# Model stack of fox attention, feed-forward, Mamba and sb attention

A Trainium2 kernel in Tile, and a series of changes to it. Each change is traced through the code, then its result is given.

The kernel takes one sequence of 512 positions and width 1024 through four sections, `fox`, `ffn`, `mamba` and `sb`, each of which first adds its weight units to one shared plan and later runs its steps. The plan is walked in order: `load` fetches a unit or a `Sums` entry into a `raw` tile with at most `NRAW` outstanding, and each unit that is not `whole` is split into high and low parts for three-term matmuls, while each `Sums` entry adds one scaled row block to a `bc` accumulator that becomes a modulation vector in `self.mods`. `run` interleaves lists of steps and calls `pump` after each step, so that loading and splitting proceed beside the matmuls. PSUM tiles come from one pool under the tags `pa` and `ps`; a section's output projection keeps two tiles per block of 128 rows in `out.pss` until the boundary or `end` reads them. Tile derives the semaphores from tile accesses and gives each tile a slot at its first write.

## The inputs

The reference program's inputs, by name, type and shape:

~~~text
x: float32 [1, 512, 1024]
c: float32 [1, 1024]
w_in: float32 [1, 1024, 2568]
b_f: float32 [1, 8]
conv_w: float32 [1, 31, 512]
conv_b: float32 [1, 512]
conv_ln_g: float32 [1, 512]
conv_ln_b: float32 [1, 512]
w_o: float32 [1, 1024, 1024]
w_ffn_in: float32 [1, 1024, 5632]
w_ffn_out: float32 [1, 2816, 1024]
mix_pre_g: float32 [1, 1024]
mix_post_g: float32 [1, 1024]
ffn_pre_g: float32 [1, 1024]
ffn_post_g: float32 [1, 1024]
ada_w: float32 [1, 1024, 6144]
ada_b: float32 [1, 6144]
c_2: float32 [1, 1024]
ada_w_2: float32 [2, 1024, 3072]
ada_b_2: float32 [2, 3072]
norm_g_2: float32 [2, 1024]
m_in_w_2: float32 [1, 1024, 5152]
m_conv_w_2: float32 [1, 4, 3072]
m_conv_b_2: float32 [1, 3072]
m_dt_bias_2: float32 [1, 32]
m_a_log_2: float32 [1, 32]
m_d_2: float32 [1, 32]
m_norm_g_2: float32 [1, 2048]
m_out_w_2: float32 [1, 2048, 1024]
kv_ada_w_2: float32 [1024, 2048]
kv_ada_b_2: float32 [2048]
kv_norm_g_2: float32 [1024]
kv_w_2: float32 [1024, 2048]
sb_in_w_2: float32 [1, 1024, 2048]
sb_out_w_2: float32 [1, 1024, 1024]
final_g_2: float32 [1024]
~~~

## The kernel

This version passes the check below. Parts that the changes do not touch are left out, as marked.

~~~python
from contextlib import ExitStack, nullcontext
from itertools import zip_longest
import concourse.bass as bass
import concourse.tile as tile
from concourse import mybir
from concourse._compat import with_exitstack
F32 = mybir.dt.float32
F32R = mybir.dt.float32r
I32 = mybir.dt.int32
BF16 = mybir.dt.bfloat16
AF = mybir.ActivationFunctionType
ALU = mybir.AluOpType
AX = mybir.AxisListType
P = 128
S = 512
D = 1024
NT = S // P
KD = D // P
EPS = 1e-6
NEG = -1.0e30
NRAW = 4
NRING = 4
DMA_STEPS = (5, 12)
LAG = 2
LO = {"conv": (1, 3), "fox": (1, 2), "ffn": (0, 1), "mamba": (0, 1), "sb": (0, 1), "start": (2, 3)}
PRIO = {
# ... lines 27 to 42 left out
RATE = (1, 2, 2, 4)
WARM = (5, 1, 1, 1, 4, 0, 6, 5)
AHEAD = 11
BOUNDARY = ("m0 a0 b0 m1 m2 a1 c0 n0 e0 c1 a2 r0 n1 f0 e1 r1 m3 c2 a3 n2 p0 e2 f1 c3 n3 e3 r2 l0 f2 p1 l1 r3 p2 "
# ... lines 47 to 70 left out
    def steps(self, ts, ks, ahead=0):
        def step(t, hf, i):
            b = self.b
            if t not in self.pss:
                self.pss[t] = [b.psum("pa" if t < 2 else "ps") for _ in range(2)]
            while self.nsplit <= i:
                with b.prio("osplit"):
                    self.split(self.nsplit)
            wh, wl = b.take(self.units[i])
            if self.nsplit <= min(ks[-1] + ahead, self.n - 1):
                with b.prio("osplit"):
                    self.split(self.nsplit)
            sp, j = self.sp[i // 2], i % 2
            tb, cs = slice(t * P, (t + 1) * P), slice(hf * 512, hf * 512 + 512)
            b.mm3(self.pss[t][hf], sp[:, j, tb], sp[:, 2 + j, tb], wh[:, 0, cs], wl[:, 0, cs], i == 0, i == self.n - 1)
            if t == NT - 1 and hf == 1:
                b.drop(self.units[i])
        for t in ts:
            self.next[t] = ks[-1] + 1
        return [lambda t=t, hf=hf, i=i: step(t, hf, i) for t in ts for hf in (0, 1) for i in ks]
    def last(self, t):
        return self.steps([t], range(self.next[t], self.n))
# ... lines 93 to 97 left out
class Body:
    def __init__(self, ctx, tc, A, out):
        self.tc, self.nc, self.A, self.out = tc, tc.nc, A, out
        pool = lambda name, bufs, **kw: ctx.enter_context(tc.tile_pool(name=name, bufs=bufs, **kw))
# ... lines 102 to 122 left out
    def order(self, i, prev):
        self.tc.add_manual_dep(i, prev.name, mybir.DependencyInfo(
            mybir.DependencyClass.NoSync, mybir.DependencyReason.DATA), reason="order")
    def wait(self, i, prev):
        self.tc.add_manual_dep(i, prev.name, mybir.DependencyInfo(
# ... lines 128 to 141 left out
    def run(self, *lists):
        order = [((i + 0.5) / len(l), n, f) for n, l in enumerate(lists) for i, f in enumerate(l)]
        for _, _, f in sorted(order, key=lambda o: o[:2]):
            f()
            self.pump()
    def prio(self, name):
        n = PRIO.get(self.stage + "." + name, PRIO.get(name, 0))
        return self.tc.high_priority(n) if n else nullcontext()
    def at(self, name, steps):
        def f(step):
            with self.prio(name):
                step()
        return [lambda step=step: f(step) for step in steps]
# ... lines 155 to 165 left out
    def psum(self, tag="ps"):
        return self.ps.tile([P, 512], F32, tag=tag, name=self.nm(tag))
    def w512(self, dt=F32):
        return self.wk.tile([P, 512], dt, tag="w512", name=self.nm("w"))
    def big(self, dt=F32):
        return self.lp.tile([P, 4, 512], dt, tag="big", name=self.nm("b"))
    def small(self, n=1):
        t = self.sm.tile([P, 8], F32, tag="sm", name=self.nm("sm"))
        return t[:, 0:n]
# ... lines 175 to 181 left out
    def load(self, upto=None):
        while self.nload < (len(self.plan) if upto is None else upto) and self.nraw < NRAW:
            u = self.plan[self.nload]
            t = self.rawp.tile([P, 1024], F32, tag="raw", name=self.nm("raw"))
            u.raw = t[:, : u.nk * u.nc]
            with self.prio("load"):
                self.nc.sync.dma_start(u.raw.rearrange("p (k c) -> p k c", k=u.nk), u.src)
            u.at = self.clock
            self.nload += 1
            self.nraw += 1
    def split(self, u):
# ... lines 193 to 195 left out
        if u.whole:
            w = self.whip.tile([P, 1024], F32, tag="whi", name=self.nm("whi"))
# ... lines 198 to 204 left out
        else:
            hi = self.whip.tile([P, 1024], F32R, tag="whi", name=self.nm("whi"))
            lo = self.wlop.tile([P, 1024], F32R, tag="wlo", name=self.nm("wlo"))
# ... lines 208 to 232 left out
    def pump(self):
# ... lines 234 to 241 left out
        if self.nsplit < len(self.plan):
            u = self.plan[self.nsplit]
            if self.clock >= u.at + DMA_STEPS[isinstance(u, Sums)] and self.advance():
                self.load()
    def after(self, n, f):
# ... lines 247 to 261 left out
    def proj_f(self, w, c0, ncol, act, evac):
        steps = []
        for u0 in range(0, ncol, 256):
            un = min(256, ncol - u0)
            kk = 4 if un > 128 else KD
            units = [self.add(Unit(w, k0, kk, c0 + u0, un)) for k0 in range(0, KD, kk)]
            for j0 in range(0, un, P):
                box = []
                def step(k, j0=j0, m=min(P, un - j0), kk=kk, un=un, u0=u0, units=units, box=box):
                    if k == 0:
                        box.append(self.psum("pa"))
                    wh, wl = self.take(units[k // kk])
                    a = act()
                    self.mm3(box[0][:m, :], wh[:, k % kk, j0 : j0 + m], wl[:, k % kk, j0 : j0 + m],
                             a[0][k // 4][:, k % 4, :], a[1][k // 4][:, k % 4, :], k == 0, k == KD - 1)
                    if j0 + m == un and k % kk == kk - 1:
                        self.drop(units[k // kk])
                    if k == KD - 1:
                        with self.prio("evac"):
                            evac((u0 + j0) // P, box[0])
                steps += [lambda k=k, f=step: f(k) for k in range(KD)]
        return steps
    def proj_32(self, w, c0, act, bias, evac):
        nc = self.nc
        u = self.add(Unit(w, 0, KD, c0, 32, whole=True))
        box = []
        def step(k0):
            if k0 == 0:
                box.append(self.psum("pa"))
            w, _ = self.take(u)
            a = act()
            for j in range(2):
                for k in range(k0, k0 + 4):
                    o = 32 * (k - k0)
                    nc.tensor.matmul(box[0][o : o + 32, :], lhsT=w[:, k, :], rhs=a[j][k // 4][:, k % 4, :].bitcast(F32),
                                     start=k0 + j == 0, stop=k0 + j == 5)
            if k0 == 4:
                self.drop(u)
        def out():
            x = self.w512()
            nc.scalar.activation(x, box[0], AF.Identity, bias=bias())
            ps = self.psum()
            for c in range(NT):
                nc.tensor.transpose(ps[:, c * P : (c + 1) * P], x[:, c * P : (c + 1) * P], self.ident)
            evac(ps.rearrange("p (c k n) -> p c n k", c=NT, k=4))
        return [lambda: step(0), lambda: step(4)], out
    def proj_t(self, w, c0, act, evac, first=False):
        units = [self.add(Unit(w, k0, 2, c0, 512, big=first and k0 < 4)) for k0 in range(0, KD, 2)]
        pss = {}
        def step(t, k):
            if k == 0:
                pss[t] = self.psum("pa")
            a = act()
            wh, wl = self.take(units[k // 2])
            tb = slice(t * P, (t + 1) * P)
            self.mm3(pss[t], a[0][k // 4][:, k % 4, tb], a[1][k // 4][:, k % 4, tb], wh[:, k % 2, :], wl[:, k % 2, :],
                     k == 0, k == KD - 1)
            if t == NT - 1 and k % 2 == 1:
                self.drop(units[k // 2])
            if k == KD - 1:
                if first:
                    self.late.append(lambda: evac(t, pss[t]))
                else:
                    with self.prio("evac_t"):
                        evac(t, pss[t])
        if first:
            return [[lambda t=t, k=k: step(t, k) for k in range(KD)] for t in range(NT)]
        return [lambda t=t, k=k + i: step(t, k) for k in range(0, KD, 2) for t in range(NT) for i in (0, 1)]
    def consts(self):
        nc, cp = self.nc, self.cp
        t = lambda sh, dt, n: cp.tile(sh, dt, name=n, tag=n)
# ... lines 333 to 366 left out
    def rows_to_cols(self, rows, name):
        nc = self.nc
        n = sum(r.shape[0] for r in rows)
        st = self.w512()
        o = 0
        for r in rows:
            nc.sync.dma_start(st[o : o + r.shape[0], 0:P], r)
            o += r.shape[0]
        c = self.cp.tile([P, n], F32, name=name, tag=name)
        def f(ps=None):
            ps = self.psum() if ps is None else ps
            nc.tensor.transpose(ps[:, :n], st[:n, 0:P], self.ident[:n, :n])
            nc.vector.tensor_copy(c, ps[:, :n])
        return c, f
    def bcast_row(self, row):
        t = self.bp.tile([P, D], F32, tag="bc", name=self.nm("bc"))
        self.nc.sync.dma_start(t, row.partition_broadcast(P))
        return t
# ... lines 385 to 389 left out
    def ada_sums(self, w, c0, c, fin):
        nc = self.nc
        box = {}
        def step(k):
            def f(raw):
                if k == 0:
                    self.summing = True
                    box["a"] = self.bp.tile([P, D], F32, tag="bc", name=self.nm("acc"))
                acc, ck = box["a"], c[:, k : k + 1]
                if k == 0:
                    nc.vector.tensor_scalar(acc, raw, ck, None, ALU.mult)
                else:
                    nc.vector.scalar_tensor_tensor(acc, raw, ck, acc, ALU.mult, ALU.add)
                if k == KD - 1:
                    self.after(16, lambda: fin(acc))
            return f
        return [Sums(w, k, c0, step(k)) for k in range(KD)]
    def ada_cols(self, w, c0, c, bias, gain, name):
        nc = self.nc
        def fin(acc):
            ps = self.psum()
            with self.prio("colsum"):
                for j in range(KD):
                    self.colsum(ps[:, j : j + 1], [acc[:, j * P : (j + 1) * P]])
            g = self.cp.tile([P, KD], F32, name=name, tag=name)
            b = self.v[bias]
            if gain is None:
                nc.vector.tensor_tensor(g, ps[:, :KD], b, ALU.add)
            else:
                nc.vector.scalar_tensor_tensor(g, ps[:, :KD], 1.0, b, ALU.add, ALU.add)
                nc.vector.tensor_tensor(g, g, self.v[gain], ALU.mult)
            self.mods[name] = g
            self.summing = False
        return self.ada_sums(w, c0, c, fin)
    def ada_row(self, w, c0, brow, grow, c, name):
        nc = self.nc
        def fin(acc):
            b = [self.w512() for _ in range(2)]
            if grow is not None:
                G = self.bcast_row(grow)
            for hf in range(2):
                nc.sync.dma_start(b[hf][0:1, :], brow[:, hf * 512 : hf * 512 + 512])
            def bias():
                for hf in range(2):
                    hs = slice(hf * 512, hf * 512 + 512)
                    nc.vector.tensor_tensor(acc[0:1, hs], acc[0:1, hs], b[hf][0:1, :], ALU.add)
            def row():
                ps, s = self.psum()[:, :256], self.w512()[:, :256]
                with self.prio("colsum"):
                    for j in range(4):
                        nc.tensor.matmul(ps[32 * j : 32 * j + 32, :], lhsT=self.ones[:, 0:32],
                                         rhs=acc[:, j * 256 : j * 256 + 256], start=True, stop=True)
                nc.scalar.copy(s, ps)
                d = self.dram.tile([4, 256], F32, name="row_" + name, tag="row_" + name)
                self.after(4, lambda: nc.sync.dma_start(d, s.rearrange("(j r) c -> j r c", j=4)[:, 0, :]))
                self.after(12, lambda: nc.sync.dma_start(acc, d.rearrange("j c -> (j c)").unsqueeze(0).partition_broadcast(P)))
                self.after(24, done)
            def done():
                if grow is not None:
                    nc.gpsimd.tensor_tensor(G, acc, G, ALU.mult)
                self.mods[name] = acc if grow is None else G
                self.summing = False
            self.after(8, bias)
            self.after(16, row)
        return self.ada_sums(w, c0, c, fin)
    def squares(self, src, scale, dst):
        junk = self.junkp.tile([P, 512], BF16, tag="junk", name=self.nm("junk"))
# ... lines 457 to 488 left out
    def new_h(self):
        return [[self.big(F32R) for _ in range(2)] for _ in range(2)]
    def block(self, t, pss, gate, norm, mod=None, h=None, keep=None):
        nc = self.nc
        x = self.x[:, t, :]
# ... lines 494 to 496 left out
        def a():
            for hf in range(2):
                if norm:
                    ss.append(self.small())
                    self.squares(pss()[hf], 1.0 / 32.0, ss[hf])
                ys.append(self.w512())
                nc.vector.tensor_tensor(ys[hf], pss()[hf], gate()[:, hs[hf]], ALU.mult)
        def b():
            rs[0] = self.small()
            return self.rstd2(*ss, rs[0]) if norm else []
        def c():
            s2 = [self.small(), self.small()]
            for hf in range(2):
                if norm:
                    nc.vector.scalar_tensor_tensor(x[:, hs[hf]], ys[hf], rs[0], x[:, hs[hf]], ALU.mult, ALU.add)
                else:
# ... lines 513 to 531 left out
        def f():
            G, Sh = (self.mods[n] for n in mod)
            y = [v.rearrange("p (k c) -> p k c", k=4) for v in xn]
            for k in range(4):
                for i in range(2):
                    g, s = G[:, 4 * i + k : 4 * i + k + 1], Sh[:, 4 * i + k : 4 * i + k + 1]
                    if i == 0:
                        nc.vector.tensor_scalar(y[i][:, k, :], pt[i][:, k, :], g, s, ALU.mult, ALU.add)
                    else:
                        nc.scalar.activation(y[i][:, k, :], pt[i][:, k, :], AF.Identity, scale=g, bias=s)
                if k == 3:
                    for i in range(2):
                        hi, lo = h()[0][i][:, :, tb], h()[1][i][:, :, tb]
                        nc.scalar.copy(hi, y[i])
                        nc.gpsimd.tensor_tensor(lo, y[i], hi.bitcast(F32), ALU.subtract)
            if keep is not None:
                for i in range(2):
                    (nc.scalar.copy, nc.vector.tensor_copy)[i](keep()[i][:, :, tb], pt[i])
        return dict(a=a, b=b, c=c, d=d, e=e, r=r, f=f)
    def boundary(self, out, gate, norm, mod, h, first, keep=None):
        nc = self.nc
        st = [self.block(t, lambda t=t: out.pss[t], gate, norm, mod, h, keep) for t in range(NT)]
        nc.scalar.activation(self.small(), self.ones[:, 0:1], AF.Sqrt, scale=0.0)
        for s in BOUNDARY.split():
# ... lines 556 to 603 left out
    def qk(self, ps, qs, ks, kx, t, mask, extra=None):
        nc = self.nc
        N = (t + 1) * P
# ... lines 607 to 616 left out
    def pv(self, Ps, v, c0, done, tag="pa"):
        nc = self.nc
        box, pts, copies = {}, {}, {}
        def trans(s, e):
            N = S - s * P
# ... lines 622 to 651 left out
    def fox(self):
# ... lines 653 to 661 left out
        c3 = self.proj_f(w, 1544, P, act, keep("val"))
        self.sums = (self.ada_cols(A["ada_w"][0], 4 * D, self.c1, "bG2", "gG2", "G2")
                     + self.ada_cols(A["ada_w"][0], 3 * D, self.c1, "bS2", None, "S2")
                     + self.ada_row(A["ada_w"][0], 2 * D, A["ada_b"][:, 2 * D : 3 * D], A["mix_post_g"], self.c1, "g1"))
        v = []
        pv = self.proj_t(w, 1024, act, lambda t, ps: nc.scalar.copy(v[0][:, t, :], ps))
        lf = []
        def ef(ps):
# ... lines 670 to 672 left out
            L = self.log1p_exp(f, 32)
# ... lines 674 to 676 left out
        X, Y, Q = [], [], []
        for i in range(4):
# ... lines 679 to 684 left out
            def ek(j, ps, i=i):
                for e in (0, 1):
                    self.stack_k(X[-1][:, 2:4, :], Y[0][:, 2 * (i % 2) : 2 * (i % 2) + 2, :], ps, e)
            self.rate = RATE[i]
            Q.append((self.proj_f(w, i * P, P, act, eq), self.proj_f(w, 512 + i * P, P, act, ek)))
        self.rate = 1
        y, at = [], []
        out = Out(self, A["w_o"][0], [4, 5, 6, 7, 0, 1, 2, 3],
                  lambda k: at[0][:, k, :] if k < 4 else y[0][:, k - 4, :], big=range(4))
        assert not self.sums
        yield
        def sigmoid(gate):
            sg = self.w512()
            nc.scalar.activation(sg, gate, AF.Sigmoid)
            return sg
        ud = [self.dram.tile([P, S + 4], F32, name=f"u{ct}", tag=f"u{ct}") for ct in range(4)]
# ... lines 701 to 792 left out
        self.run(Q[0][1][4:])
        at.append(self.big())
        pr = {}
        def scores(i):
            pr[i] = Ps, rs, ri = self.probs(), self.small(8), self.small(8)
            def step(t, e):
                N = (t + 1) * P
# ... lines 800 to 810 left out
        def attend(i, tag="pa"):
            def done(ps):
                row = self.psum()
                for t in range(NT):
                    for e in (0, 1):
                        nc.tensor.matmul(row[64 * e : 64 * e + 64, t * P : (t + 1) * P], rhs=self.ident,
                                         lhsT=pr[i][2][:, 2 * t + e : 2 * t + e + 1].to_broadcast([P, 64]),
                                         start=True, stop=True)
                R = self.w512()
                nc.scalar.copy(R, row)
                nc.vector.tensor_tensor(at[0][:, i, :], ps, R, ALU.mult)
            return self.pv(lambda: pr[i][0], v[0], i * P, done, tag)
        main = [q for i in range(1, 4) for q in Q[i]]
# ... lines 824 to 833 left out
        def square(ct):
# ... lines 835 to 838 left out
            if ct == 3:
                nc.gpsimd.tensor_tensor(sq, box["sq", 1], sq, ALU.add)
        def factor():
            ps, m = self.psum(), self.small(4)
            with self.prio("colsum"):
# ... lines 844 to 850 left out
        def scale(ct):
            (nc.vector, nc.gpsimd)[ct % 2].tensor_tensor(yc[:, ct, :], yc[:, ct, :], box["r"], ALU.mult)
            nc.scalar.activation(yc[:, ct, :], yc[:, ct, :], AF.Silu, scale=self.v_ln_g[:, ct : ct + 1],
                                 bias=self.v_ln_b[:, ct : ct + 1])
        ln = [mean] + [lambda ct=ct: square(ct) for ct in range(4)] + [factor]
        ln += [lambda ct=ct: scale(ct) for ct in range(4)]
        idle = [lambda: None]
        for i in range(3):
            self.run(main[2 * i], self.at("attend", attend(i - 1)) if i else self.at("ln", ln[:6]))
            self.run(main[2 * i + 1], self.at("scores", scores(i)) + idle, self.at("ln", ln[6:]) if i == 0 else [])
        self.run(out.steps((0, 1), (0, 1)), self.at("attend_last", attend(2, "ps")))
        self.run(out.steps((0, 1), (2, 3)), self.at("scores_last", scores(3)) + idle)
        self.run(out.steps((0, 1), (4, 5)), self.at("attend_last", attend(3, "ps")))
        self.run(out.steps((2, 3), range(4)))
        self.h = self.new_h()
        self.boundary(out, lambda: self.mods["g1"], True, ("G2", "S2"), act, self.first["ffn"])
    def ffn(self):
        nc, A = self.nc, self.A
        w = A["w_ffn_in"][0]
        a2, kw = A["ada_w_2"], A["kv_ada_w_2"]
        F = 2816
        g, gt, box = [], {}, {}
        act = lambda: self.h
        def egt(t, ps):
            gt[t] = self.w512()
            nc.scalar.activation(gt[t], ps, AF.Silu)
        def eut(t, ps):
            nc.vector.tensor_tensor(gt[t], ps, gt[t], ALU.mult)
            pt = self.psum()
            for j in range(4):
                nc.tensor.transpose(pt[:, j * P : (j + 1) * P], gt[t][:, j * P : (j + 1) * P], self.ident)
            nc.scalar.copy(g[0][:, :, t * P : (t + 1) * P], pt.rearrange("p (j c) -> p j c", j=4))
        self.first["ffn"] = self.proj_t(w, 0, act, egt, first=True)
        self.sums = (self.ada_row(A["ada_w"][0], 5 * D, A["ada_b"][:, 5 * D : 6 * D], A["ffn_post_g"], self.c1, "g2")
                     + self.ada_cols(a2[0], D, self.c2, "bGm", "gGm", "Gm")
                     + self.ada_cols(a2[0], 0, self.c2, "bSm", None, "Sm")
                     + self.ada_cols(kw, D, self.c2, "bGk", "gGk", "Gk")
                     + self.ada_cols(kw, 0, self.c2, "bSk", None, "Sk")
                     + self.ada_cols(a2[1], D, self.c2, "bGs", "gGs", "Gs")
                     + self.ada_cols(a2[1], 0, self.c2, "bSs", None, "Ss"))
        ut = self.proj_t(w, F, act, eut)
        main = []
        for u0 in range(512, F, 256):
            self.rate = 1 if u0 < 2048 else 2
            gs = {}
            def eg(j, ps, gs=gs):
                gs[j] = self.w512()
                nc.scalar.activation(gs[j], ps, AF.Silu)
            def eu(j, ps, gs=gs, u0=u0):
                i = u0 // P + j
                if i // 4 == len(g):
                    g.append(self.big())
                nc.vector.tensor_tensor(g[i // 4][:, i % 4, :], ps, gs[j], ALU.mult)
            main += self.proj_f(w, u0, 256, act, eg) + self.proj_f(w, F + u0, 256, act, eu)
        self.rate = 1
        out = Out(self, A["w_ffn_out"][0], list(range(F // P)), lambda k: g[k // 4][:, k % 4, :])
        assert not self.sums
        yield
        self.stage = "ffn"
        g.append(self.big())
        self.run(ut)
        self.run(main)
        self.run(out.rest(0))
        self.h = self.new_h()
        self.boundary(out, lambda: self.mods["g2"], True, ("Gm", "Sm"), act, self.first["mamba"])
    def mamba(self):
        nc, A = self.nc, self.A
        cp = self.cp
        T = lambda sh, n, dt=F32: cp.tile(sh, dt, tag=n, name=n)
        w = A["m_in_w_2"][0]
        act = lambda: self.h
        got, z, xsT, BC, yT = {}, {}, {}, [], []
        mw, mb = lambda: self.m_conv_w, lambda: self.v_mconv_b
        def ez(g):
            def f(t, ps):
                if t == 0:
                    z[g] = self.big()
                nc.scalar.activation(z[g][:, t, :], ps, AF.Silu)
            return f
        def conv(idx, dst):
            def f(j, ps):
                i = idx + j
                cv = self.w512()
                nc.scalar.activation(cv, ps, AF.Identity, scale=mw()[:, 72 + i : 73 + i], bias=mb()[:, i : i + 1])
                for d in (1, 2, 3):
                    m = (3 - d) * 24 + i
                    nc.vector.scalar_tensor_tensor(cv[:, d:], ps[:, : S - d], mw()[:, m : m + 1], cv[:, d:],
                                                   ALU.mult, ALU.add)
                nc.scalar.activation(dst(j), cv, AF.Silu)
            return f
        def dst(g):
            def f(j):
                if j == 0:
                    xsT[g] = self.big()
                return xsT[g][:, j, :]
            return f
        def pxbc(g):
            return (self.proj_f(w, 4096 + g * P, P, act, conv(16 + g, lambda j: BC[0][:, 2 * (g % 2), :]))
                    + self.proj_f(w, 4608 + g * P, P, act, conv(20 + g, lambda j: BC[0][:, 2 * (g % 2) + 1, :]))
                    + self.proj_f(w, 2048 + g * 512, 512, act, conv(4 * g, dst(g))))
        self.first["mamba"] = self.proj_t(w, 0, act, ez(0), first=True)
        QT = []
        def edt(ps):
            qt = self.w512().rearrange("p (n k) -> p n k", n=4)
            QT.append(qt)
            dt = self.w512()[:, :P]
            nc.vector.tensor_reduce(dt.rearrange("p (c n) -> p c n", c=NT), ps, AX.X, ALU.add)
            L = self.log1p_exp(dt, P)
            nc.scalar.activation(an, an, AF.Exp)
            nc.vector.scalar_tensor_tensor(qt[:, 0, :], dt, 0.0, L, ALU.max, ALU.add)
        pdt, dt1 = self.proj_32(w, 5120, act, lambda: self.dt_bias, edt)
        a2 = A["ada_w_2"]
        self.sums = self.ada_row(a2[0], 2 * D, A["ada_b_2"][0:1, 2 * D :], None, self.c2, "gm")
        main = [pxbc(0)]
        for g in range(1, 4):
            main.append((self.proj_t(w, (g - 1) * 512, act, ez(g - 1)) if g > 1 else []) + pxbc(g))
        main.append(self.proj_t(w, 3 * 512, act, ez(3)))
        out = Out(self, A["m_out_w_2"][0], list(range(16)), lambda k: yT[k // 4][:, k % 4, :])
        assert not self.sums
        yield
        self.stage = "mamba"
        BC.append(self.big())
        self.run(pdt)
        cum = self.w512()[:32, :]
        cumd = self.dram.tile([1, 32 * S], F32, name="cumd", tag="cumd")
        an = self.w512()[:, :32]
        nc.sync.dma_start(an, A["m_a_log_2"][0:1, :].partition_broadcast(P))
        dec = T([P, P], "dec")
        def dt2():
            a = self.w512()[:, :P]
            v4 = lambda ap: ap.rearrange("p (c k) -> p c k", c=NT)
            nc.vector.scalar_tensor_tensor(v4(a), v4(QT[0][:, 0, :]), -1.0,
                                           an.unsqueeze(1).to_broadcast([P, NT, 32]), ALU.mult, ALU.mult)
            ps = self.psum()
            nc.tensor.matmul(ps[:, 0:P], lhsT=self.U, rhs=a, start=True, stop=True)
            nc.tensor.matmul(ps[:, P : 2 * P], lhsT=self.ones, rhs=a, start=True, stop=True)
            nc.scalar.mul(QT[0][:, 1, :], ps[:, 0:P], -1.0)
# ... lines 988 to 1006 left out
        def ssd(g):
            box = {}
            B, C = lambda: BC[0][:, 2 * (g % 2), :], lambda: BC[0][:, 2 * (g % 2) + 1, :]
            hs = slice(8 * g, 8 * g + 8)
            q = lambda n, c: hb(QT[0][:, n, 32 * c + 8 * g : 32 * c + 8 * g + 8])
            cs_ = [slice(c * P, (c + 1) * P) for c in range(NT)]
            def scores():
                ps = self.psum()
                for cs in cs_:
                    nc.tensor.matmul(ps[:, cs], lhsT=B()[:, cs], rhs=C()[:, cs], start=True, stop=True)
                box["sc"] = self.w512()
                nc.scalar.copy(box["sc"], ps)
            def parts(a, hi, lo):
                nc.scalar.copy(hi, a)
                nc.gpsimd.tensor_tensor(lo, a, hi.bitcast(F32), ALU.subtract)
            def bt():
                ps = self.psum()
                for cs in cs_[:3]:
# ... lines 1025 to 1030 left out
                nc.sync.dma_start(box["ng"], A["m_norm_g_2"][0:1, g * 512 : g * 512 + 512].partition_broadcast(P))
            def rows(i):
                box["M", i] = self.big()
                nc.sync.dma_start(box["M", i].rearrange("p a b -> p (a b)"),
                                  cumd[0:1, (2 * g + i) * 4 * S : (2 * g + i + 1) * 4 * S].partition_broadcast(P))
            def decay(i):
                hh = 8 * g + i
                m = box["M", i // 4][:, i % 4, :]
# ... lines 1039 to 1044 left out
                box["decayed"] = nc.vector.tensor_tensor(m, m, box["sc"], ALU.mult)
            def xs(c):
                if c == 0:
                    box["y"] = self.big()
# ... lines 1049 to 1071 left out
            def off(c):
# ... lines 1073 to 1078 left out
                nc.gpsimd.tensor_tensor(y, y, yo, ALU.add)
            def state(c):
                pu = self.psum()
                t = box["CB"]
# ... lines 1083 to 1090 left out
                    nc.vector.tensor_tensor(new, pu, new, ALU.add)
                parts(new, *box["sp", c])
            def gate(c):
                if c == 0:
                    box["ss"] = self.small(4)
                y = box["y"][:, c, :]
                nc.vector.tensor_tensor(y, y, z[g][:, c, :], ALU.mult)
                self.squares(y, 512.0 ** -0.5, box["ss"][:, c : c + 1])
            def factor():
                m = self.small(4)
                nc.vector.tensor_scalar(m, box["ss"], EPS, None, ALU.add)
                box["r"], steps = self.rsqrt(m, lambda: self.small(4))
                self.side(steps)
                yT.append(self.big())
            def norm(c):
                y = box["y"][:, c, :]
                nc.vector.scalar_tensor_tensor(y, y, box["r"][:, c : c + 1], box["ng"], ALU.mult, ALU.mult)
            def trans(c):
                y = box["y"][:, c, :]
                ps = self.psum()
                for j in range(4):
                    nc.tensor.transpose(ps[:, j * P : (j + 1) * P], y[:, j * P : (j + 1) * P], self.ident)
                nc.scalar.copy(yT[g][:, :, cs_[c]], ps.rearrange("p (j c) -> p j c", j=4))
            L = lambda f, *a: self.at(f.__name__, [lambda: f(*a)])[0]
            both = lambda *fs: lambda: [f() for f in fs]
            s = [both(L(rows, 0), L(rows, 1), L(scores)), L(bt), L(xs, 0)]
            s += [both(*(L(decay, i) for i in range(4))), both(*(L(decay, i) for i in range(4, 8)))]
            for c in range(NT):
                if c + 1 < NT:
                    s += [L(xs, c + 1), L(state, c)]
                s += [L(diag, c)]
                if c > 0:
                    s += [L(off, c)]
            e = [both(L(gate, 0), L(gate, 1)), both(L(gate, 2), L(gate, 3)), L(factor), L(norm, 0)]
            for c in range(NT):
                e += ([L(norm, c + 1)] if c + 1 < NT else []) + [L(trans, c)]
            return s, e
        for g in range(3):
            s, e = ssd(g)
            self.run(main[g + 1], s + e)
        s, e = ssd(3)
        self.run(main[4], s)
        self.run(out.steps((0, 1), range(4)), e)
        self.run(out.steps((2, 3), range(4), 2))
        self.run(out.rest(4))
        self.h = self.new_h()
        self.xnT = [self.big(), self.big()]
        self.boundary(out, lambda: self.mods["gm"], False, ("Gk", "Sk"), act, self.first["sb"], lambda: self.xnT)
    def sb(self):
        nc, A = self.nc, self.A
        kw, qw = A["kv_w_2"], A["sb_in_w_2"][0]
        act = lambda: self.h
        vs, ots, X, Y, zt = [], [], [], [], {}
        h4 = [[None, None], [None, None]]
        def ev(hf):
            def f(t, ps):
                if t == 0:
                    vs.append(self.big())
                nc.scalar.copy(vs[hf][:, t, :], ps)
            return f
        self.first["sb"] = self.proj_t(kw, 1024, act, ev(0), first=True)
        self.sums = self.ada_row(A["ada_w_2"][1], 2 * D, A["ada_b_2"][1:2, 2 * D :], None, self.c2, "gs")
        pv1 = self.proj_t(kw, 1024 + 512, act, ev(1))
        def ez(i, ps):
            zt[i] = self.w512()
            nc.scalar.activation(zt[i], ps, AF.Sigmoid)
            nc.vector.tensor_tensor(zt[i], ps, zt[i], ALU.mult)
        fill = []
        for i in range(9):
# ... lines 1160 to 1163 left out
            def ek(j, ps, i=i):
                if not Y:
                    Y.append(self.bp.tile([P, D], F32R, tag="bc", name=self.nm("kx")).rearrange("p (a b) -> p a b", a=2))
# ... lines 1167 to 1171 left out
            if i < 8:
                f += self.proj_f(kw, i * P, P, act, ek)
            fill.append(f)
        out = Out(self, A["sb_out_w_2"][0], list(range(8)), lambda k: ots[k // 4][:, k % 4, :], big=(4, 5, 6, 7))
        assert not self.sums
        yield
        self.stage = "sb"
        def mod(k):
            if k % 4 == 0:
                for i in (0, 1):
                    h4[i][k // 4] = self.big(F32R)
            g, s = self.mods["Gs"][:, k : k + 1], self.mods["Ss"][:, k : k + 1]
            y = self.w512()
            nc.scalar.activation(y, self.xnT[k // 4][:, k % 4, :], AF.Identity, scale=g, bias=s)
            hi, lo = h4[0][k // 4][:, k % 4, :], h4[1][k // 4][:, k % 4, :]
            nc.vector.tensor_copy(hi, y)
            (nc.vector, nc.gpsimd)[k % 2].tensor_tensor(lo, y, hi.bitcast(F32), ALU.subtract)
        self.run(pv1, self.at("mod", [lambda k=k: mod(k) for k in range(KD)]))
        self.run(fill[0])
        pr = {}
        def scores(i):
            Ps = pr[i] = self.probs()
            def step(t, e):
                N = (t + 1) * P
                ps = self.psum()
                self.qk(ps, X[i][:, e, :], X[i][:, 2 + e, :], Y[0][:, e, :], t, None)
                pr_, R = Ps[e][t], self.w512()
                nc.scalar.activation(R[:, :N], ps[:, :N], AF.Sigmoid, scale=-1.0)
                nc.scalar.activation(pr_, ps[:, :N], AF.Sigmoid)
                nc.vector.tensor_tensor_scan(R[:, 0:N][:, ::-1], R[:, 0:N][:, ::-1], self.own[:, S - N : S][:, ::-1], 0.0,
                                             ALU.mult, ALU.max)
                nc.gpsimd.tensor_tensor(pr_[:, : N - 1], pr_[:, : N - 1], R[:, 1:N], ALU.mult)
                nc.gpsimd.memset(pr_[:, N - 1 : N], 0.0)
            return [lambda t=t, e=e: step(t, e) for t in (3, 2, 1, 0) for e in (0, 1)]
        def attend(i, tag="pa"):
            def done(ps):
                if i % 4 == 0:
                    ots.append(self.big())
                nc.vector.tensor_tensor(ots[i // 4][:, i % 4, :], ps, zt[i], ALU.mult)
            return self.pv(lambda: pr[i], vs[i // 4], i % 4 * P, done, tag)
        for i in range(8):
            f = fill[i + 1] if i < 7 else fill[8] + out.steps((0, 1), range(4))
            n = 12 if i < 7 else 10
            self.run(f[:n], self.at("sb_attend", attend(i - 1)) if i else [])
            self.run(f[n:], self.at("sb_scores", scores(i)))
        self.run(out.steps((0, 1), (4, 5)), self.at("attend_last", attend(7, "ps")))
        gate = self.mods["gs"]
        fg = self.bcast_row(A["final_g_2"].unsqueeze(0))
        nc.scalar.activation(self.small(), self.ones[:, 0:1], AF.Sqrt, scale=0.0)
        def end(t):
            st = self.block(t, lambda: out.pss[t], lambda: gate, False)
            st["a"]()
            st["c"]()
            r = self.small()
            for f in st["d"](r):
                f()
            o = [self.w512(), self.w512()]
            hs = [slice(0, 512), slice(512, 1024)]
            nc.gpsimd.tensor_tensor(o[0], self.x[:, t, hs[0]], fg[:, hs[0]], ALU.mult)
            nc.scalar.mul(o[0], o[0], r)
            nc.vector.scalar_tensor_tensor(o[1], self.x[:, t, hs[1]], r, fg[:, hs[1]], ALU.mult, ALU.mult)
            for i in range(2):
                nc.sync.dma_start(self.out[0, t * P : (t + 1) * P, hs[i]], o[i])
        self.run(out.steps((0,), (6, 7)))
        end(0)
        self.run(out.steps((1,), (6, 7)))
        end(1)
        self.run(out.steps((2,), range(8)))
        end(2)
        self.run(out.steps((3,), range(8)))
        end(3)
    def startup(self):
        nc, A, cp = self.nc, self.A, self.cp
        rows = lambda ap: ap.rearrange("a (n p) -> (a n) p", p=P)
        aw, ab = A["ada_w"][0], A["ada_b"]
        st = self.w512()
        nc.sync.dma_start(st[0:8, 0:P], rows(A["c"]))
        nc.scalar.dma_start(st[8:24, 0:P], rows(ab[:, 0 : 2 * D]))
        sg = self.w512()
        nc.scalar.dma_start(sg[0:8, 0:P], rows(A["mix_pre_g"]))
        for t in range(NT):
            nc.sync.dma_start(self.x[:, t, :], A["x"][0, t * P : (t + 1) * P, :])
# ... lines 1254 to 1278 left out
        self.conv_w = cp.tile([P, P], F32, name="cw", tag="cw")
# ... lines 1280 to 1288 left out
        v0 = cp.tile([P, 24], F32, name="v0", tag="v0")
# ... lines 1290 to 1294 left out
        for t in range(NT):
# ... lines 1296 to 1311 left out
            warm(1 + t)
        sums = self.psum("pa")
        def first_sum(b):
            for k in range(KD):
                for j in range(0, P, 32):
                    nc.tensor.matmul(sums[j : j + 32, b : b + 1], lhsT=raws[0][:, k, b * P + j : b * P + j + 32],
                                     rhs=self.c1[:, k : k + 1], start=k == 0, stop=k == KD - 1)
        first_sum(0)
        Rp = self.as_row(r)
        self.advance()
        R = self.w512()
# ... lines 1323 to 1341 left out
        def first_ones(k):
            for b in (0, 1):
                self.colsum(sums[:, 2 * k + b : 2 * k + b + 1], [accs[k][0][:, b * P : (b + 1) * P]])
        vs = {}
        def first_v(k):
            vs[k] = self.w512()
            nc.vector.tensor_tensor(vs[k], xT[k // 4][:, k % 4, :], R, ALU.mult)
        def first_cols(k, between=None):
            s, g = self.small(), self.small()
            nc.vector.scalar_tensor_tensor(g, sums[:, 2 * k + 1 : 2 * k + 2], v0[:, 8 + k : 9 + k], v0[:, 16 + k : 17 + k],
                                           ALU.add, ALU.mult)
            nc.vector.tensor_tensor(s, sums[:, 2 * k : 2 * k + 1], v0[:, k : k + 1], ALU.add)
            v, y = vs[k], self.w512()
            hi, lo = (self.h[i][k // 4][:, k % 4, :] for i in (0, 1))
# ... lines 1356 to 1364 left out
        self.first_sums, self.first_ones, self.first_cols, self.first_v = first_sums, first_ones, first_cols, first_v
        self.ada_raw, self.first_psum = ada_raw, sums
    def first_rstd(self, a, b):
        nc = self.nc
# ... lines 1369 to 1377 left out
    def vectors(self):
        nc, A, cp = self.nc, self.A, self.cp
        rows = lambda ap: ap.rearrange("a (n p) -> (a n) p", p=P)
        ab, b2, kb = A["ada_b"], A["ada_b_2"], A["kv_ada_b_2"].unsqueeze(0)
        cr, f0 = self.rows_to_cols([rows(A["conv_ln_g"]), rows(A["conv_ln_b"]), rows(A["m_conv_b_2"]), rows(A["c_2"]),
                                    rows(A["conv_b"])], "vec")
        self.m_conv_w, f1 = self.rows_to_cols([A["m_conv_w_2"][0].rearrange("t (n p) -> (t n) p", p=P)], "m_conv_w")
        bg, f2 = self.rows_to_cols([rows(ab[:, 3 * D : 5 * D]), rows(A["ffn_pre_g"]), rows(b2[0:1, 0 : 2 * D]),
                                    rows(A["norm_g_2"]), rows(b2[1:2, 0 : 2 * D]), rows(kb),
                                    rows(A["kv_norm_g_2"].unsqueeze(0))], "bg")
        for i, n in enumerate(("bS2", "bG2", "gG2", "bSm", "bGm", "gGm", "gGs", "bSs", "bGs", "bSk", "bGk", "gGk")):
            self.v[n] = bg[:, 8 * i : 8 * i + 8]
        self.v_ln_g, self.v_ln_b, self.v_mconv_b, self.v_conv_b = cr[:, 0:4], cr[:, 4:8], cr[:, 8:32], cr[:, 40:44]
        self.b_f, self.dt_bias, self.Db = (cp.tile([P, n], F32, name=s, tag=s)
# ... lines 1392 to 1396 left out
        def step():
            for f in (f0, f1, f2):
                f()
            nc.scalar.activation(self.c2, cr[:, 32:40], AF.Silu)
        return step
    def build(self):
        cp = self.cp
        self.x = cp.tile([P, NT, D], F32, name="x", tag="x")
        self.c1 = cp.tile([P, KD], F32, name="c1", tag="c1")
        self.c2 = cp.tile([P, KD], F32, name="c2", tag="c2")
# ... lines 1407 to 1413 left out
def tile_kernel(ctx: ExitStack, tc: tile.TileContext, args, out):
    Body(ctx, tc, args, out).build()
_INS = [
    "x", "c", "w_in", "b_f", "conv_w", "conv_b", "conv_ln_g", "conv_ln_b", "w_o", "w_ffn_in", "w_ffn_out",
    "mix_pre_g", "mix_post_g", "ffn_pre_g", "ffn_post_g", "ada_w", "ada_b", "c_2", "ada_w_2", "ada_b_2", "norm_g_2",
    "m_in_w_2", "m_conv_w_2", "m_conv_b_2", "m_dt_bias_2", "m_a_log_2", "m_d_2", "m_norm_g_2", "m_out_w_2",
    "kv_ada_w_2", "kv_ada_b_2", "kv_norm_g_2", "kv_w_2", "sb_in_w_2", "sb_out_w_2", "final_g_2",
]
_OUT = (1, S, D)
def kernel(**inputs):
# ... lines 1424 to 1428 left out
    for name in _INS:
        a = _np.ascontiguousarray(inputs[name])
        arrays[f"in_{name}_dram"] = a
        args[name] = nc.dram_tensor(f"in_{name}_dram", a.shape, mybir.dt.from_np(a.dtype), kind="ExternalInput").ap()
    out = nc.dram_tensor("out_0_dram", _OUT, F32, kind="ExternalOutput").ap()
# ... lines 1434 to 1438 left out
~~~

## The check

Each version is built for the chip and then run in the instruction-level simulator with its race detector on. The run must end, and the outputs must be finite and agree with the reference within bounds. A version can fail by a data race (a PSUM bank conflict among them), a semaphore race, a deadlock, NaN or inf, wrong values, a read of memory that it has not written, or a refusal by the build. The simulator fills memory that was never written with NaN and refuses most reads of bytes that still belong to an earlier tile. Tile gives a tile its slot at its first write; tiles of one tag take their slots in the order in which the code first writes them, while other ready work may be reordered; a deadlock over slots is found when the kernel is built.

## Change 1, to the kernel above

This one passes the check and is taken as given; a later change starts from it.

~~~diff
--- before.py
+++ after.py
@@ -886,12 +886,10 @@
                      + self.ada_cols(a2[0], 0, self.c2, "bSm", None, "Sm")
                      + self.ada_cols(kw, D, self.c2, "bGk", "gGk", "Gk")
                      + self.ada_cols(kw, 0, self.c2, "bSk", None, "Sk")
-                     + self.ada_cols(a2[1], D, self.c2, "bGs", "gGs", "Gs")
-                     + self.ada_cols(a2[1], 0, self.c2, "bSs", None, "Ss"))
+                     + self.ada_cols(a2[1], D, self.c2, "bGs", "gGs", "Gs"))
         ut = self.proj_t(w, F, act, eut)
         main = []
         for u0 in range(512, F, 256):
-            self.rate = 1 if u0 < 2048 else 2
             gs = {}
             def eg(j, ps, gs=gs):
                 gs[j] = self.w512()
@@ -902,7 +900,6 @@
                     g.append(self.big())
                 nc.vector.tensor_tensor(g[i // 4][:, i % 4, :], ps, gs[j], ALU.mult)
             main += self.proj_f(w, u0, 256, act, eg) + self.proj_f(w, F + u0, 256, act, eu)
-        self.rate = 1
         out = Out(self, A["w_ffn_out"][0], list(range(F // P)), lambda k: g[k // 4][:, k % 4, :])
         assert not self.sums
         yield
@@ -960,7 +957,8 @@
             nc.vector.scalar_tensor_tensor(qt[:, 0, :], dt, 0.0, L, ALU.max, ALU.add)
         pdt, dt1 = self.proj_32(w, 5120, act, lambda: self.dt_bias, edt)
         a2 = A["ada_w_2"]
-        self.sums = self.ada_row(a2[0], 2 * D, A["ada_b_2"][0:1, 2 * D :], None, self.c2, "gm")
+        self.sums = (self.ada_row(a2[0], 2 * D, A["ada_b_2"][0:1, 2 * D :], None, self.c2, "gm")
+                     + self.ada_cols(a2[1], 0, self.c2, "bSs", None, "Ss"))
         main = [pxbc(0)]
         for g in range(1, 4):
             main.append((self.proj_t(w, (g - 1) * 512, act, ez(g - 1)) if g > 1 else []) + pxbc(g))
@@ -1112,16 +1110,17 @@
                     nc.tensor.transpose(ps[:, j * P : (j + 1) * P], y[:, j * P : (j + 1) * P], self.ident)
                 nc.scalar.copy(yT[g][:, :, cs_[c]], ps.rearrange("p (j c) -> p j c", j=4))
             L = lambda f, *a: self.at(f.__name__, [lambda: f(*a)])[0]
-            both = lambda *fs: lambda: [f() for f in fs]
-            s = [both(L(rows, 0), L(rows, 1), L(scores)), L(bt), L(xs, 0)]
-            s += [both(*(L(decay, i) for i in range(4))), both(*(L(decay, i) for i in range(4, 8)))]
+            s = [L(rows, 0), L(rows, 1), L(scores), L(bt), L(xs, 0)] + [L(decay, i) for i in range(8)]
+            s.insert(-2, L(state, 0))
             for c in range(NT):
                 if c + 1 < NT:
-                    s += [L(xs, c + 1), L(state, c)]
+                    s += [L(xs, c + 1)]
                 s += [L(diag, c)]
                 if c > 0:
                     s += [L(off, c)]
-            e = [both(L(gate, 0), L(gate, 1)), both(L(gate, 2), L(gate, 3)), L(factor), L(norm, 0)]
+                if 0 < c < NT - 1:
+                    s += [L(state, c)]
+            e = [L(gate, c) for c in range(NT)] + [L(factor), L(norm, 0)]
             for c in range(NT):
                 e += ([L(norm, c + 1)] if c + 1 < NT else []) + [L(trans, c)]
             return s, e
~~~

## Change 2, on top of change 1

~~~diff
--- before.py
+++ after.py
@@ -885,8 +885,7 @@
                      + self.ada_cols(a2[0], D, self.c2, "bGm", "gGm", "Gm")
                      + self.ada_cols(a2[0], 0, self.c2, "bSm", None, "Sm")
                      + self.ada_cols(kw, D, self.c2, "bGk", "gGk", "Gk")
-                     + self.ada_cols(kw, 0, self.c2, "bSk", None, "Sk")
-                     + self.ada_cols(a2[1], D, self.c2, "bGs", "gGs", "Gs"))
+                     + self.ada_cols(kw, 0, self.c2, "bSk", None, "Sk"))
         ut = self.proj_t(w, F, act, eut)
         main = []
         for u0 in range(512, F, 256):
@@ -958,6 +957,7 @@
         pdt, dt1 = self.proj_32(w, 5120, act, lambda: self.dt_bias, edt)
         a2 = A["ada_w_2"]
         self.sums = (self.ada_row(a2[0], 2 * D, A["ada_b_2"][0:1, 2 * D :], None, self.c2, "gm")
+                     + self.ada_cols(a2[1], D, self.c2, "bGs", "gGs", "Gs")
                      + self.ada_cols(a2[1], 0, self.c2, "bSs", None, "Ss"))
         main = [pxbc(0)]
         for g in range(1, 4):
~~~

The Gs column sums move from ffn's `self.sums` to mamba's, between the gm row sums and the Ss column sums. Two things are to be checked: whether the `bc` slots hold gm's accumulator up to mamba's boundary alongside those of Gs and Ss, and whether all 24 sums are placed and finished so that `mods["Gs"]` and `mods["Ss"]` exist when sb's mod reads them.

`ada_row` for gm passes `grow` as None, so its `acc` stays as `self.mods["gm"]` until mamba's boundary reads it. `ada_cols` takes one `bc` tile, last read by the `colsum` calls in `fin`. g2's `nc.gpsimd.tensor_tensor(G, acc, G, ALU.mult)` needs two `bc` tiles at once, so the tag has at least two slots. gm holds one; Gs and Ss use another in turn, once ffn's boundary, whose units all precede gm's sums in the plan, has freed g2's `G`. With two slots, Ss's first write waits for Gs's colsums, which need only a `ps` slot, and mamba's Out opens its `ps` tiles at `out.steps((2, 3), range(4), 2)`, after `main[4]`.

After mamba sets `self.sums`, `main[0]` and `main[1]` add 6 units each, `main[2]` and `main[3]` 10 each. At one sum per unit the 24th follows `main[3]`'s second unit. Units and sums in `self.plan` are consumed through the single index `self.nsplit`, so all 24 are passed before the third unit is taken, at step 16 of `main[3]`'s 80. `self.after(16, lambda: fin(acc))` then falls inside mamba, and both entries exist before `mod` reads them. ffn's remaining 40 sums match its 4 + 36 units.

Verdict: it passes the check.

Result: the version passed the check.

## Change 3, to the kernel above

~~~diff
--- before.py
+++ after.py
@@ -902,7 +902,6 @@
                     g.append(self.big())
                 nc.vector.tensor_tensor(g[i // 4][:, i % 4, :], ps, gs[j], ALU.mult)
             main += self.proj_f(w, u0, 256, act, eg) + self.proj_f(w, F + u0, 256, act, eu)
-        self.rate = 1
         out = Out(self, A["w_ffn_out"][0], list(range(F // P)), lambda k: g[k // 4][:, k % 4, :])
         assert not self.sums
         yield
~~~

The reset of `self.rate` to 1 after ffn's main loop is removed, so ffn's Out, mamba and sb place their sums at rate 2. Two things are to be checked: whether the `raw` tiles can still deliver each weight unit when two Sums follow every unit in the plan, and whether the `bc` accumulators of gm and gs, now begun or finished earlier, find slots beside the other `bc` tiles such as `kx`.

`load` follows the plan order with at most `NRAW = 4` tiles outstanding. The raw tile of a `Sums` entry has one reader, the `tensor_scalar` at k == 0 or the `scalar_tensor_tensor` after it; of these, only the one at k == 0 can wait for a slot, that of `acc`. ffn places 4 + 24 sums at rate 1 and 24 at rate 2, so Ss has begun and its last four follow Out's first two units. gm's eight follow four of `pxbc(0)`'s six units, gs's eight follow `pv1`'s four. Units behind a pair are delivered once `acc` has its slot.

`nc.gpsimd.tensor_tensor(G, acc, G, ALU.mult)` needs two `bc` tiles at once, so two slots exist. gm's first sum stands behind all 22 Out units and the units of `self.first["mamba"]`, so the ffn boundary that frees g2's `G` needs no raw tile behind it. gm and gs pass `grow` as None and take one tile each. gm's ends at mamba's boundary, whose units precede gs's first sum; then gs's accumulator and `kx` are the two. `fg` follows `scores(7)`, the last reader of `kx`. Two slots therefore suffice.

Verdict: it passes the check.

Result: the version passed the check.

## Change 4, on top of change 2

~~~diff
--- before.py
+++ after.py
@@ -1213,7 +1213,7 @@
             n = 12 if i < 7 else 10
             self.run(f[:n], self.at("sb_attend", attend(i - 1)) if i else [])
             self.run(f[n:], self.at("sb_scores", scores(i)))
-        self.run(out.steps((0, 1), (4, 5)), self.at("attend_last", attend(7, "ps")))
+        self.run(out.steps((0, 1), (4, 5)), self.at("attend_last", attend(7)))
         gate = self.mods["gs"]
         fg = self.bcast_row(A["final_g_2"].unsqueeze(0))
         nc.scalar.activation(self.small(), self.ones[:, 0:1], AF.Sqrt, scale=0.0)
~~~

The last call of sb's attend, for i = 7, takes the PSUM tile that it hands to `done` from the default tag `pa` instead of `ps`. Two things are to be checked: whether `ots[1]` receives attend(7)'s result before the out.steps that consume its last slice, and whether a `pa` slot can come free for attend(7) while `out.pss[0]` and `out.pss[1]` are still accumulating.

For i = 7, `done` writes `ots[1][:, 3, :]`. It runs beside `out.steps((0, 1), (4, 5))`, whose `ahead` is 0, so operands are split only up to index 5. Index 7 is split in `out.steps((0,), (6, 7))`, traced later, so the slice is written before its reader in program order.

`out.steps` opens `b.psum("pa" if t < 2 else "ps")` twice per t. `out.steps((0, 1), range(4))`, joined to `fill[8]`, has already written four `pa` tiles. Each is [128, 512] F32, one 2 KiB bank. The Trainium skill's page "PSUM — Partial Sum Buffer" gives eight banks per partition, so this pool's two tags, which get the pool's `bufs` slots each, have at most four slots each, and every `pa` slot is held.

attend(7) needs a fifth. A slot returns only after `end(0)` or `end(1)` has read its `out.pss`, behind the matmul with `i == self.n - 1`, i = 7. That matmul needs `ots[1][:, 3, :]`, which `done` computes from attend(7)'s own `pa` tile. Each side waits for the other, and the build finds the deadlock.

Verdict: it deadlocks.

Result: the version deadlocked.

~~~text
DeadlockException: Deadlock detected!
Tile pa_2148_11676 (needed by I-11677, InstMatmult from kernel.py::643) is waiting for a slot of tag 'pa' of pool 'ps' (bufs=4); all of that tag's slots are held by pa_2108_11477, pa_2109_11478, pa_2128_11570, pa_2129_11571.
If the tiles on a line above must be live at the same time, raise bufs= for their tag or give some of them another tag.
  line 1433, in kernel: with tile.TileContext(nc) as tc:
~~~
